# A change to a kernel

A Trainium2 kernel in Tile. Each change is traced through the code before it is run; then its result is given, and at the end why.

## The inputs

From the reference program:

~~~python
D_MODEL = 1024
BATCH = 1
SEQ = 256
DEPTH = 2
CHUNK = 64
N_A = DEPTH // 2
N_B = DEPTH - N_A
N_DENSE = (DEPTH + 1) // 2
N_MOE = DEPTH // 2
GMLP_CHUNK = 128
A_FFN = 6 * D_MODEL
A_HALF = A_FFN // 2
A_GROUPS = 8
A_GROUP_DIM = A_HALF // A_GROUPS
B_HEAD_DIM = 64
B_HEADS = D_MODEL // B_HEAD_DIM
Q_BLOCK = 128
D_FF = ((8 * D_MODEL // 3 + 255) // 256) * 256
N_EXPERTS = 8
TOP_K = 2
D_EXPERT = 7 * D_MODEL // 2
RMS_EPS = 1e-6
NEG_INF = -1e30
kernel_name = "yoco_gmlp_fox_moe_trunk"
_drawn_inputs = setup_inputs
def setup_inputs(seed: int = 0) -> dict:
    key = jax.random.key(seed)
    ks = jax.random.split(key, 24)
    def dense(k, shape, fan_in, s=1.0):
        return jax.random.normal(k, shape, jnp.float32) * (s * fan_in ** -0.5)
    def gain(k, shape):
        return 1.0 + 0.02 * jax.random.normal(k, shape, jnp.float32)
    return {
        "x": jax.random.normal(ks[0], (BATCH, SEQ, D_MODEL), jnp.float32),
        "a_norm_g": gain(ks[1], (N_A, D_MODEL)),
        "a_w_in": dense(ks[2], (N_A, D_MODEL, A_FFN), D_MODEL),
        "a_v_norm_g": gain(ks[3], (N_A, A_HALF)),
        "a_w_spatial": dense(ks[4], (N_A, A_GROUPS, GMLP_CHUNK, GMLP_CHUNK), GMLP_CHUNK, 0.5),
        "a_b_spatial": 1.0 + 0.1 * jax.random.normal(ks[5], (N_A, A_GROUPS, GMLP_CHUNK), jnp.float32),
        "a_w_out": dense(ks[6], (N_A, A_HALF, D_MODEL), A_HALF),
        "f_norm_g": gain(ks[7], (N_DENSE, D_MODEL)),
        "f_w_in": dense(ks[8], (N_DENSE, D_MODEL, 2 * D_FF), D_MODEL),
        "f_w_out": dense(ks[9], (N_DENSE, D_FF, D_MODEL), D_FF),
        "kv_norm_g": gain(ks[10], (D_MODEL,)),
        "kv_w": dense(ks[11], (D_MODEL, 2 * D_MODEL + B_HEADS), D_MODEL),
        "kv_b_f": 4.0 + 0.1 * jax.random.normal(ks[12], (B_HEADS,), jnp.float32),
        "k_norm_g": gain(ks[13], (B_HEAD_DIM,)),
        "b_norm_g": gain(ks[14], (N_B, D_MODEL)),
        "b_w_in": dense(ks[15], (N_B, D_MODEL, 2 * D_MODEL), D_MODEL),
        "q_norm_g": gain(ks[16], (N_B, B_HEAD_DIM)),
        "b_w_out": dense(ks[17], (N_B, D_MODEL, D_MODEL), D_MODEL),
        "m_norm_g": gain(ks[18], (N_MOE, D_MODEL)),
        "m_w_router": dense(ks[19], (N_MOE, D_MODEL, N_EXPERTS), D_MODEL),
        "m_w_in": dense(ks[20], (N_MOE, N_EXPERTS, D_MODEL, 2 * D_EXPERT), D_MODEL),
        "m_w_out": dense(ks[21], (N_MOE, N_EXPERTS, D_EXPERT, D_MODEL), D_EXPERT),
    }
def setup_inputs(seed=0):
    import zlib
    import numpy as np
    out = dict(_drawn_inputs(seed))
    spreads = {}
    factors = {'a_v_norm_g': 3.438,
     'kv_norm_g': 8.0,
     'kv_b_f': 3.807,
     'k_norm_g': 5.066,
     'b_norm_g': 4.507,
     'q_norm_g': 8.0,
     'm_norm_g': 2.68}
    for name, (base, spread) in spreads.items():
        noise = np.random.default_rng([zlib.crc32(name.encode()), seed]).standard_normal(out[name].shape)
        drawn = base * np.exp(spread * noise) if base else spread * noise
        out[name] = __import__('jax').numpy.asarray(drawn.astype(out[name].dtype))
    for name, factor in factors.items():
        out[name] = (out[name] * factor).astype(out[name].dtype)
    return out
~~~

## The kernel

This version passes the check below. Parts that the changes do not touch are left out, as marked.

~~~python
from contextlib import ExitStack
import numpy as np
import concourse.bacc as bacc
import concourse.bass as bass
import concourse.tile as tile
from concourse import mybir
from concourse._compat import with_exitstack
from concourse.bass_utils import run_bass_kernel_spmd
from concourse.masks import make_identity
F32 = mybir.dt.float32
F32R = mybir.dt.float32r
BF16 = mybir.dt.bfloat16
I32 = mybir.dt.int32
U32 = mybir.dt.uint32
AF = mybir.ActivationFunctionType
ALU = mybir.AluOpType
AX = mybir.AxisListType
P = 128
D = 1024
KT = D // P
T = 256
TT = T // P
A_HALF = 3072
GD = 384
NG = 8
D_FF = 2816
NF = D_FF // 256
NH = 16
HD = 64
NE = 8
D_EXP = 3584
NJ = D_EXP // 256
EPS = 1e-6
FAR = 1e30
HE = HD + 2
BIG = TT * NH * HE
UNIT = 2048
HALF = 1024
N_BIG = 14
N_PARTS = 6
MAGIC = float(0x5F3759DF)
class Stream:
    def __init__(self, nc, big, parts_pool, units, depth):
        self.nc, self.big, self.pool, self.units = nc, big, parts_pool, units
        self.raw, self.parts = [], []
        self.low = nc.vector
        self.next = self.col = 0
        self.set_depth(depth)
    def set_depth(self, depth):
        self.depth = depth
        self.fill()
    def fill(self):
        while len(self.raw) < self.depth and self.next < len(self.units):
            u = self.units[self.next]
            self.next += 1
            if callable(u):
                u()
                continue
            f = u.shape[1]
            t = self.big.tile([P, BIG], F32, name="w_raw", tag="big")
            self.nc.sync.dma_start(t[:, :f], u)
            self.raw.append((t, f))
    def split(self):
        rest = self.split_high()
        return bool(rest and rest())
    def split_high(self):
        if not self.raw:
            return None
        t, f = self.raw[0]
        n = f if f <= HALF else f // 2
        src = t[:, self.col : self.col + n]
        hi = self.pool.tile([P, HALF], F32R, name="w_hi", tag="hi")
        lo = self.pool.tile([P, HALF], F32R, name="w_lo", tag="lo")
        self.nc.scalar.copy(hi[:, :n], src)
        self.parts.append((hi[:, :n], lo[:, :n]))
        self.col += n
        done = self.col == f
        if done:
            self.raw.pop(0)
            self.col = 0
        def rest(low=None, fill=True):
            (low or self.low).tensor_sub(lo[:, :n], src, hi[:, :n].bitcast(F32))
            if done and fill:
                self.fill()
            return True
        return rest
    def ahead(self, held=0, limit=N_PARTS):
        while len(self.parts) < min(N_PARTS - held, limit) and self.split():
            pass
    def take(self, held=0, limit=N_PARTS):
        self.ahead(held + 1 if self.parts else held, limit)
        return self.parts.pop(0)
    def take_one(self):
        if not self.parts:
            self.split()
        return self.parts.pop(0)
def phase(nc, pool, size):
    nc.gpsimd.memset(pool.tile([P, size // 4], F32, name="phase"), 0.0)
@with_exitstack
def trunk(ctx: ExitStack, tc: tile.TileContext, a, out):
    nc = tc.nc
    ctx.enter_context(tc.manual_schedule())
    PS = bass.MemoryType.PSUM
    const = ctx.enter_context(tc.tile_pool(name="const", bufs=1))
    bigp = ctx.enter_context(tc.tile_pool(name="bigp", bufs=N_BIG))
    parts_pool = ctx.enter_context(tc.tile_pool(name="parts", bufs=N_PARTS))
    gains = ctx.enter_context(tc.tile_pool(name="gains", bufs=1))
    small = ctx.enter_context(tc.tile_pool(name="small", bufs=2))
    pads = ctx.enter_context(tc.tile_pool(name="pads", bufs=1))
    phase(nc, pads, 64)
    xnp = ctx.enter_context(tc.tile_pool(name="xnp", bufs=4))
    ps_mm = ctx.enter_context(tc.tile_pool(name="psmm", bufs=2, space=PS))
    ps_aux = ctx.enter_context(tc.tile_pool(name="psaux", bufs=2, space=PS))
    ps_acc = ctx.enter_context(tc.tile_pool(name="psacc", bufs=4, space=PS))
    def mm_bank():
        return ps_mm.tile([P, 512], F32, name="mm", tag="mm")
    def aux_bank():
        return ps_aux.tile([P, 512], F32, name="aux", tag="aux")
    def acc_bank():
        return ps_acc.tile([P, 512], F32, name="acc", tag="acc")
    def big(dt, name):
        return bigp.tile([P, BIG], dt, name=name, tag="big")
    def bigT(dt, name):
        return big(dt, name)[:, :UNIT].rearrange("p (k n) -> p k n", k=KT)
    def bigN(dt, name):
        return big(dt, name)[:, :UNIT].rearrange("p (t d) -> p t d", t=TT)
    def tok(t):
        return slice(t * P, (t + 1) * P)
    def mm3(o, x, w, start, stop):
        nc.tensor.matmul(o, x[0], w[0], start=start, stop=False)
        nc.tensor.matmul(o, x[0], w[1], start=False, stop=False)
        nc.tensor.matmul(o, x[1], w[0], start=False, stop=stop)
    side = []
    def pop_side(n=1):
        for _ in range(n):
            if side:
                side.pop(0)()
    gain = {}
    def gain_tile():
        return gains.tile([P, D], F32, name="gain", tag="gain")
    def load_gain(name, eng=nc.sync):
        g = gain_tile()
        eng.dma_start(g, a[name].partition_broadcast(P))
        gain[name] = g
    h = const.tile([P, TT, D], F32, name="h")
    g_a = const.tile([P, KT], F32, name="g_a")
# ... lines 147 to 151 left out
    pa = ga.enter_context(tc.tile_pool(name="pa", bufs=1))
    pb = ga.enter_context(tc.tile_pool(name="pb", bufs=2))
    def load_group(g):
        def go():
            gvs[g] = pb.tile([P, GD], F32, name="gv", tag="gv", bufs=1)
            nc.sync.dma_start(gvs[g], a["a_gv"][g * GD : (g + 1) * GD].partition_broadcast(P))
            wsps[g] = pb.tile([P, P], F32, name="wsp", tag="wsp", bufs=1)
            nc.sync.dma_start(wsps[g], a["a_sp"][g])
        return go
# ... lines 161 to 184 left out
    def moe_units(dense_first):
        r = []
        for s in range(NE * NJ):
            e, j = divmod(s, NJ)
            r += [a["m_in"][e, j, 0], a["m_in"][e, j, 1]]
            if dense_first and s == 2:
                r += [a["m_out"][0, 0]]
            if s > (1 if dense_first else 0):
                r += [a["m_out"][(s - 1) // NJ, (s - 1) % NJ]]
        last = a["m_out"][NE - 1, NJ - 1]
        r += [last[:, :HALF], last[:, HALF:]]
        return r
    units += moe_units(True)
    ws = Stream(nc, bigp, parts_pool, units, 6)
    iota_e = const.tile([P, NE], F32, name="iota_e")
    number = const.tile([P, TT], F32, name="number")
    ssh = const.tile([P, TT], F32, name="ssh")
    spare = const.tile([P, 1], F32, name="spare")
    ident = const.tile([P, P], F32, name="ident")
    make_identity(nc, ident)
    wr = const.tile([P, KT * NE], F32, name="wr")
    wr2 = const.tile([P, KT, 2 * NE], F32R, name="wr2")
    iota_1 = const.tile([P, T], F32, name="iota_1")
    for t, pattern, base, step in (
        (iota_e, [[1, NE]], 0, 0), (iota_1, [[1, T]], 1, 0), (number, [[P, TT]], 1, 1)
    ):
        nc.gpsimd.iota(t, pattern, base=base, channel_multiplier=step, allow_small_or_imprecise_dtypes=True)
    strict = const.tile([P, P], BF16, name="strict")
    ones = const.tile([P, P], BF16, name="ones")
    nc.gpsimd.memset(strict, 1.0)
    nc.gpsimd.memset(ones, 1.0)
    nc.gpsimd.affine_select(strict, strict, [[1, P]], ALU.is_gt, 0.0, base=0, channel_multiplier=-1)
    def router_weights():
        nc.gpsimd.dma_start(wr, a["wr"])
        wr3 = wr.rearrange("p (k n) -> p k n", k=KT)
        nc.scalar.copy(wr2[:, :, :NE], wr3)
        nc.vector.tensor_sub(wr2[:, :, NE:], wr3, wr2[:, :, :NE].bitcast(F32))
    def rsqrt(y, ss, scale, steps=False):
        n = ss.shape[1]
        v = small.tile([P, n], F32, name="rs_v", tag=f"v{n}")
        t = small.tile([P, n], F32, name="rs_t", tag=f"t{n}")
        todo = [
            lambda: nc.vector.tensor_scalar(v, ss, scale, EPS, ALU.mult, ALU.add),
            lambda: nc.vector.tensor_scalar(y.bitcast(I32), v.bitcast(I32), -0.5, MAGIC, ALU.mult, ALU.add),
            lambda: nc.vector.tensor_scalar(v, v, -0.5, None, op0=ALU.mult),
        ]
        def square_(c):
            nc.vector.scalar_tensor_tensor(t[:, c], y[:, c], v[:, c], y[:, c], ALU.mult, ALU.mult)
        def newton(c):
            nc.vector.scalar_tensor_tensor(y[:, c], t[:, c], 1.5, y[:, c], ALU.add, ALU.mult)
        for _ in range(3):
# ... lines 236 to 248 left out
    def square(t, room=None):
        sq = xn_tile() if room is None else room
        nc.scalar.activation(sq, h[:, t, :], AF.Square, accum_out=ssh[:, t : t + 1])
    def times_gain(xn, t, b, g):
        cs = slice(b * 512, (b + 1) * 512)
        nc.vector.tensor_mul(xn[:, cs], h[:, t, cs], g[:, cs])
    def xn_tile():
        return xnp.tile([P, D], F32, name="xn", tag="xn")
    def normed(t, r, g):
        xn = xn_tile()
        nc.vector.scalar_tensor_tensor(xn, h[:, t, :], r[:, t : t + 1], g, ALU.mult, ALU.mult)
        return xn
    def to_T_half(xn, t, x, b):
        pt = aux_bank().rearrange("p (k n) -> p k n", k=4)
        for k in range(4):
            nc.tensor.transpose(pt[:, k], xn[:, (4 * b + k) * P : (4 * b + k + 1) * P], ident)
        oh = x[0][:, 4 * b : 4 * b + 4, tok(t)]
        ol = x[1][:, 4 * b : 4 * b + 4, tok(t)]
        nc.scalar.copy(oh, pt)
        nc.vector.tensor_sub(ol, pt, oh.bitcast(F32))
    def to_T(xn, t, x):
        for b in range(2):
            to_T_half(xn, t, x, b)
    def pairT(name):
        return bigT(F32R, name + "h"), bigT(F32R, name + "l")
    def at(x, k, t):
        return x[0][:, k, tok(t)], x[1][:, k, tok(t)]
    def cols(w, c0, c1):
        return w[0][:, c0:c1], w[1][:, c0:c1]
    def natural(bank, x, n, evac, mid=None):
        ps = [bank() for _ in range(TT)]
        for q in range(4):
            w = ws.take()
            for t in range(TT):
                for k2 in range(2):
                    k = 2 * q + k2
                    mm3(ps[t][:, :n], at(x, k, t), cols(w, k2 * n, (k2 + 1) * n), k == 0, k == KT - 1)
            if mid is not None and q == 1:
                mid()
            pop_side()
        ws.ahead(1)
        for t in range(TT):
            evac(t, ps[t][:, :n])
    def some_k(ps, x, n, w, t, k0, k1):
        for k in range(k0, k1):
            if k // 2 == len(w):
                w.append(ws.take_one())
            c = k % 2 * n
            mm3(ps[t][:, :n], at(x, k, t), cols(w[k // 2], c, c + n), k == 0, k == KT - 1)
    def natural_first(bank, x, n, evac, halves):
        ps = [bank() for _ in range(TT)]
        w = []
        some_k(ps, x, n, w, 0, 0, 4)
        halves[0]()
        ws.split()
        some_k(ps, x, n, w, 0, 4, 8)
        halves[1]()
        ws.ahead(4)
        some_k(ps, x, n, w, 1, 0, 8)
        ws.ahead(1)
        for t in range(TT):
            evac(t, ps[t][:, :n])
    def last_out(part, w, acc, g, x, also=None):
        xn = [xn_tile() for _ in range(TT)]
        def add(t, b):
            hs = h[:, t, b * 512 : (b + 1) * 512]
            nc.vector.tensor_add(hs, hs, acc[t][b])
            times_gain(xn[t], t, b, g)
# ... lines 317 to 332 left out
    def idle():
        for _ in range(5):
            nc.tensor.matmul(nothing, zeros[:, :P], zeros, start=True, stop=True)
# ... lines 336 to 347 left out
        def hi(b):
            nc.scalar.copy(x[0][:, ks[b], tok(t)], xg[:, ks[b]])
        def lo(b, eng):
            eng.tensor_sub(x[1][:, ks[b], tok(t)], xg[:, ks[b]], x[0][:, ks[b], tok(t)].bitcast(F32))
# ... lines 352 to 362 left out
    bs = pa.tile([P, NG], F32, name="bs")
    nc.gpsimd.dma_start(bs, a["a_bs"])
    vbig = [big(F32, "v") for _ in range(4)]
    def vcol(t, c):
        o = ((c % 2) * TT + t) * GD
        return vbig[c // 2][:, o : o + GD]
    ssv = pa.tile([P, TT, NG], F32, name="ssv")
    rstd = None
    def norms():
        nonlocal rstd
        rstd = small.tile([P, TT], F32, name="rstd", tag="rstd")
        rsqrt(rstd, ssh, 1.0 / D)
    def warm(func):
        nc.scalar.activation(spare, spare, func)
    def evac_v(c):
        def go(t, ps):
            nc.scalar.activation(vcol(t, c), ps, AF.Gelu, scale=rstd[:, t : t + 1])
            junk = pb.tile([P, GD], F32, name="junk", tag="junk")
            nc.vector.scalar_tensor_tensor(
                junk, vcol(t, c), 1.0, vcol(t, c), ALU.mult, ALU.mult, accum_out=ssv[:, t, c : c + 1]
            )
        return go
    ps, w = [mm_bank() for _ in range(TT)], []
# ... lines 386 to 403 left out
    ss = pa.tile([P, TT], F32, name="ssum")
    rv = pa.tile([P, TT], F32, name="rv")
# ... lines 406 to 408 left out
    def out_a(g, k, w, t, bs=(0, 1)):
        for b in bs:
            mm3(acc[t][b], at(yT[g], k, t), cols(w, b * 512, (b + 1) * 512), g == 0 and k == 0, g == NG - 1 and k == 2)
    ready = {}
    def prepare(g):
# ... lines 414 to 417 left out
        todo = [(wsp, pb.tile([P, P], F32R, name="wsh", tag="wsh"), pb.tile([P, P], F32R, name="wsl", tag="wsl"))]
        v2 = big(F32R, "vs")
        for t in range(TT):
            vn = pb.tile([P, GD], F32, name="vn", tag="junk")
            nc.vector.scalar_tensor_tensor(vn, vcol(t, g), rv[:, t : t + 1], gv, ALU.mult, ALU.mult)
            todo.append((vn, *(v2[:, (2 * t + i) * GD : (2 * t + i + 1) * GD] for i in range(2))))
        for src, hi, _ in todo:
# ... lines 425 to 431 left out
    def gated(g):
        ut, sp = [], []
        def evac(t, ps):
            u = pb.tile([P, GD], F32, name="u", tag="u")
            nc.scalar.activation(u, ps, AF.Gelu, scale=rstd[:, t : t + 1])
            ut.append(u)
# ... lines 438 to 445 left out
    def transposed_a(g, ys):
        y2 = big(F32R, "y")[:, : 6 * T].rearrange("p (i k n) -> p i k n", i=2, k=3)
        yT[g] = y2[:, 0], y2[:, 1]
        for t in range(TT):
            pt = aux_bank()[:, : 3 * P].rearrange("p (k n) -> p k n", k=3)
            for k in range(3):
                nc.tensor.transpose(pt[:, k], ys[t][:, k * P : (k + 1) * P], ident)
            oh, ol = (y[:, :, tok(t)] for y in yT[g])
            nc.scalar.copy(oh, pt)
            nc.vector.tensor_sub(ol, pt, oh.bitcast(F32))
# ... lines 456 to 471 left out
    halves, _ = last_out(lambda k, w, t, b: out_a(NG - 1, k, w, t, (b,)), w, acc, gain["f_g"], x)
# ... lines 473 to 476 left out
    pb = gf.enter_context(tc.tile_pool(name="fb", bufs=2))
    def swiglu_gate(pool, ps, r, s=None):
        if s is None:
            s = pool.tile([P, 256], F32, name="silu", tag="silu", bufs=1)
        g = pool.tile([P, 256], F32, name="glu", tag="glu")
        nc.scalar.activation(s, ps[:, 0:256], AF.Silu, scale=r)
        nc.vector.scalar_tensor_tensor(g, ps[:, 256:512], r, s, ALU.mult, ALU.mult)
        return g
    gT = {}
    def out_f(c, k, w, t, bs=(0, 1)):
        for b in bs:
            mm3(acc[t][b], at(gT[c], k, t), cols(w, b * 512, (b + 1) * 512), c == 0 and k == 0, c == NF - 1 and k == 1)
    def transposed_f(c, gs):
        gT[c] = (
            pb.tile([P, 2, T], F32R, name="gh", tag="gh"),
            pb.tile([P, 2, T], F32R, name="gl", tag="gl"),
        )
        pt = aux_bank().rearrange("p (k n) -> p k n", k=2)
        for t in range(TT):
            for k in range(2):
                nc.tensor.transpose(pt[:, k, tok(t)], gs[t][:, k * P : (k + 1) * P], ident)
        nc.scalar.copy(gT[c][0], pt)
        nc.vector.tensor_sub(gT[c][1], pt, gT[c][0].bitcast(F32))
    prev = []
    for c in range(NF):
        cur = []
        def evac(t, ps):
            cur.append(swiglu_gate(pb, ps, rstd[:, t : t + 1]))
        if c == 0:
            warm(AF.Silu)
            natural_first(acc_bank, x, 512, evac, [halves[0], lambda: [halves[1](), square(0), square(1), norms()]])
        else:
            natural(mm_bank, x, 512, evac, lambda: transposed_f(c - 1, prev))
            if c == 1:
                acc = [[acc_bank() for _ in range(2)] for _ in range(TT)]
            for k in range(2):
                w = ws.take()
                for t in range(TT):
                    out_f(c - 1, k, w, t)
                if k == 0 and c == NF - 1:
                    transposed_f(c, cur)
        prev = cur
        if c == NF - 3:
            ws.set_depth(4)
    w = {k: ws.take(held=k) for k in range(2)}
    ws.ahead(3)
    x = pairT("xkv")
    halves, _ = last_out(lambda k, w, t, b: out_f(NF - 1, k, w, t, (b,)), w, acc, gain["kv_g"], x)
# ... lines 525 to 527 left out
    pa = gb.enter_context(tc.tile_pool(name="ba", bufs=1))
    pb = gb.enter_context(tc.tile_pool(name="bb", bufs=2))
    p3 = gb.enter_context(tc.tile_pool(name="bc", bufs=3))
    gk = pa.tile([P, HD], F32, name="gk")
    gq = pa.tile([P, HD], F32, name="gq")
    bf = pa.tile([P, NH], F32, name="bf")
    phase(nc, pa, 64)
    wf = pa.tile([P, KT * NH], F32, name="wf")
    nc.gpsimd.dma_start(wf, a["wf"])
    nc.gpsimd.dma_start(gk, a["k_g"].partition_broadcast(P))
    nc.gpsimd.dma_start(gq, a["q_g"].partition_broadcast(P))
    nc.gpsimd.dma_start(bf, a["b_f"].partition_broadcast(P))
    u01 = pa.tile([P, TT, T], F32, name="u01")
    nc.gpsimd.memset(u01, 1.0)
    for t in range(TT):
        nc.gpsimd.affine_select(
            u01[:, t, :], u01[:, t, :], [[1, T]], ALU.is_ge, 0.0, base=-t * P, channel_multiplier=-1
        )
    mask = pa.tile([P, 3 * P], F32, name="mask")
    nc.gpsimd.memset(mask, 0.0)
    for c in (0, 2):
        m = mask[:, c * P : (c + 1) * P]
        nc.gpsimd.affine_select(m, m, [[-1, P]], ALU.is_ge, FAR, base=0, channel_multiplier=1)
    wfh = pa.tile([P, KT, NH], F32R, name="wfh")
    wfl = pa.tile([P, KT, NH], F32R, name="wfl")
    def into(dst, c, scaled):
        def go(t, ps):
            o = dst(t, c)
            ps = ps.rearrange("p (h d) -> p h d", d=HD)
            if scaled:
                nc.scalar.activation(o, ps, AF.Copy, scale=rstd[:, t : t + 1])
            else:
                nc.scalar.copy(o, ps)
        return go
    def head_norm(x, gain_, name):
        ss = pa.tile([P, TT * NH], F32, name=name + "ss")
        r = pa.tile([P, TT * NH], F32, name=name + "r")
        shape = [P, NH, HD]
        def heads(t):
            return x[:, t, :, 0:HD]
        def squares(t):
            sq = xnp.tile([P, D], F32, name="hsq", tag="xn").rearrange("p (h d) -> p h d", d=HD)
            nc.scalar.activation(sq, heads(t), AF.Square)
            nc.vector.tensor_reduce(ss[:, t * NH : (t + 1) * NH], sq, AX.X, ALU.add)
        def by_rstd(t):
            rt = r[:, t * NH : (t + 1) * NH]
            nc.vector.tensor_mul(heads(t), heads(t), rt[:, :, None].to_broadcast(shape))
        def by_gain(t):
            nc.vector.tensor_mul(heads(t), heads(t), gain_[:, None, :].to_broadcast(shape))
        return (
            [lambda t=t: squares(t) for t in range(TT)]
            + [lambda: rsqrt(r, ss, 1.0 / HD)]
            + [lambda t=t: by_rstd(t) for t in range(TT)]
            + [lambda t=t: by_gain(t) for t in range(TT)]
        )
    def heads(name):
        return big(F32, name).rearrange("p (t h d) -> p t h d", t=TT, d=HE)
    def part_of(x):
        return lambda t, c: x[:, t, 8 * c : 8 * c + 8, 0:HD]
    def heads_T(x, xT, hd, bank=aux_bank):
        pt = bank().rearrange("p (k n) -> p k n", k=2)
        for k in range(2):
            for t in range(TT):
                nc.tensor.transpose(pt[:HE, k, tok(t)], x[:, t, hd + k, :], ident)
        i = hd % KT
        nc.scalar.copy(xT[hd // KT][:HE, i : i + 2, :], pt[:HE])
    kn = heads("kn")
    natural_first(mm_bank, x, 512, into(part_of(kn), 0, True), [halves[0], lambda: [halves[1](), square(0), square(1), norms()]])
    xb = pairT("xb")
    xns = {}
    def b_norm(t):
        xns[t] = normed(t, rstd, gain["b_g"])
    fT = pa.tile([NH, T], F32, name="fT")
    def forget():
        wf3 = wf.rearrange("p (k n) -> p k n", k=KT)
        router_weights()
        nc.scalar.copy(wfh, wf3)
        nc.vector.tensor_sub(wfl, wf3, wfh.bitcast(F32))
        nc.vector.tensor_scalar(gq, gq, -(HD**-0.5), None, op0=ALU.mult)
    def forget_mm():
        pf = aux_bank()[:NH, :T]
        for k in range(KT):
            mm3(pf, (wfh[:, k], wfl[:, k]), (x[0][:, k], x[1][:, k]), k == 0, k == KT - 1)
        nc.vector.tensor_copy(fT, pf)
    def sm(name):
        return pa.tile([P, TT, NH], F32, name=name)
    z, e1, s1, s2, q1, lf = sm("z"), sm("e1"), sm("s1"), sm("s2"), sm("q1"), sm("lf")
    def forget_z():
        pz = aux_bank()[:, : TT * NH].rearrange("p (t n) -> p t n", t=TT)
        for t in range(TT):
            nc.tensor.transpose(pz[:, t], fT[:, tok(t)], ident[:NH, :NH])
            nc.vector.scalar_tensor_tensor(z[:, t], pz[:, t], rstd[:, t : t + 1], bf, ALU.mult, ALU.add)
        nc.vector.scalar_tensor_tensor(e1, z, -1.0, z, ALU.mult, ALU.max)
        nc.scalar.activation(e1, e1, AF.Exp, scale=-1.0)
    def forget_log():
        nc.vector.tensor_scalar(s1, e1, 2.0, None, op0=ALU.add)
        nc.vector.reciprocal(s1, s1)
        nc.vector.tensor_mul(s1, s1, e1)
        nc.vector.tensor_mul(s2, s1, s1)
        nc.vector.tensor_scalar(q1, s2, 1.0 / 15, None, op0=ALU.mult)
        for n in (13, 11, 9, 7, 5, 3):
            nc.vector.scalar_tensor_tensor(q1, q1, 1.0 / n, s2, ALU.add, ALU.mult)
        nc.vector.scalar_tensor_tensor(q1, q1, 1.0, s1, ALU.add, ALU.mult)
        nc.vector.tensor_scalar(z, z, 0.0, None, op0=ALU.min)
        nc.vector.scalar_tensor_tensor(lf, q1, -2.0, z, ALU.mult, ALU.add)
    def forget_sum():
        pc = aux_bank()[:, : TT * NH].rearrange("p (t n) -> p t n", t=TT)
        nc.tensor.matmul(pc[:, 0], u01[:, 0, 0:P], lf[:, 0], start=True, stop=True)
        for t in range(TT):
            nc.tensor.matmul(pc[:, 1], u01[:, t, P:T], lf[:, t], start=t == 0, stop=t == TT - 1)
        nc.vector.tensor_scalar(qn[:, :, :, HD], pc, -1.0, None, op0=ALU.mult)
        nc.vector.tensor_copy(kn[:, :, :, HD + 1], pc)
    def both(*fs):
        return lambda: [f() for f in fs]
    side += [
        lambda: b_norm(0),
        both(lambda: b_norm(1), lambda: to_T(xns[0], 0, xb)),
        both(lambda: to_T(xns[1], 1, xb), forget),
        forget_mm,
    ]
    natural(acc_bank, x, 512, into(part_of(kn), 1, True))
    side += head_norm(kn, gk, "k")
    side.insert(2, forget_z)
    side.insert(4, forget_log)
    load_gain("m_g")
    qn = heads("qn")
    nc.gpsimd.memset(qn[:, :, :, HD + 1], 1.0)
    nc.gpsimd.memset(kn[:, :, :, HD], 1.0)
    natural(mm_bank, xb, 512, into(part_of(qn), 0, False))
    side += [forget_sum]
    natural(acc_bank, xb, 512, into(part_of(qn), 1, False))
    ws.set_depth(3)
    kT = [bigT(F32, "kT") for _ in range(2)]
    qpieces = head_norm(qn, gq, "q")
    kpieces = [lambda i=i: heads_T(kn, kT, i) for i in range(0, NH, 2)]
    side += [both(q, *kpieces[i : i + 2]) for q, i in zip(qpieces[:4], range(0, 8, 2))] + qpieces[4:]
    vn = bigN(F32, "vn")
    v_into = [
        into(lambda t, c: vn[:, t, c * 512 : (c + 1) * 512].rearrange("p (h d) -> p h d", d=HD), c, True)
        for c in range(2)
    ]
    natural(mm_bank, x, 512, v_into[0])
    gateT = bigT(F32, "gateT")
    qT = [bigT(F32, "qT") for _ in range(2)]
    todo = list(range(0, NH, 2))
    for db in range(KT):
        w = ws.take()
        pg = acc_bank()[:, :T]
        for k in range(KT):
            mm3(pg, cols(w, k * P, (k + 1) * P), (xb[0][:, k], xb[1][:, k]), k == 0, k == KT - 1)
        nc.scalar.activation(gateT[:, db, :], pg, AF.Sigmoid)
        if side:
            pop_side()
        else:
            heads_T(qn, qT, todo.pop(0))
    warm(AF.Exp)
    og = (bigT(F32R, "ogh"), bigT(F32R, "ogl"))
    ws.set_depth(4)
    work = big(F32, "work")
    def ring(i):
        return work[:, i * 3 * P : (i + 1) * 3 * P]
    blocks = ((0, slice(0, P)), (1, slice(P, 3 * P)))
    def scores(hd):
        ps = aux_bank()[:, : 3 * P]
        q, k = (x[hd // KT][:HE, hd % KT] for x in (qT, kT))
        for t, cs in blocks:
            nc.tensor.matmul(ps[:, cs], q[:, tok(t)], k[:, : (t + 1) * P], start=True, stop=True)
        return ps
    def exps(hd, ps):
        pr = ring(hd % 3)
        mx = p3.tile([P, 2], F32, name="mx", tag="mx")
        dn = p3.tile([P, 2], F32, name="dn", tag="dn")
        for t, cs in blocks:
            nc.vector.tensor_tensor_reduce(
                out=pr[:, cs], in0=ps[:, cs], in1=mask[:, cs], scale=1.0, scalar=FAR,
                op0=ALU.add, op1=ALU.min, accum_out=mx[:, t : t + 1],
            )
        for t, cs in blocks:
            nc.scalar.activation(
                pr[:, cs], pr[:, cs], AF.Exp, bias=mx[:, t : t + 1], scale=-1.0, accum_out=dn[:, t : t + 1]
            )
        return pr, dn
    def probs(pr, dn):
        nc.vector.reciprocal(dn, dn)
        for t, cs in blocks:
            nc.vector.tensor_scalar(pr[:, cs], pr[:, cs], dn[:, t : t + 1], None, op0=ALU.mult)
    def probs_T(hd, pr):
        pt = mm_bank()[:, : 3 * P]
        for c in range(3):
            nc.tensor.transpose(pt[:, c * P : (c + 1) * P], pr[:, c * P : (c + 1) * P], ident)
        pT = ring(3 + hd % 2)
        nc.scalar.copy(pT, pt)
        return pT
    def values(i, po):
        pT = [pTs.pop(2 * i + r) for r in range(2)]
        for t, cs in ((0, slice(0, T)), (1, slice(T, 3 * P))):
            for r in range(2):
                hs = slice((2 * i + r) * HD, (2 * i + r + 1) * HD)
                o = po[r * HD : (r + 1) * HD, t * P : T]
                nc.tensor.matmul(o, vn[:, t, hs], pT[r][:, cs], start=t == 0, stop=t == 1, skip_group_check=True)
    def gated_values(i, po):
        o1 = pb.tile([P, T], F32, name="o1", tag="o1")
        nc.vector.tensor_mul(o1, po[:, :T], gateT[:, i, :])
        nc.gpsimd.tensor_copy(og[0][:, i, :], o1)
        nc.gpsimd.tensor_sub(og[1][:, i, :], o1, og[0][:, i, :].bitcast(F32))
    prs, pTs = {}, {}
    def attend(st):
        if st < NH:
            ps = scores(st)
        pair = 0 <= st - 3 < NH and st % 2 == 0
        if pair:
            po = acc_bank() if st < NH - 1 else aux_bank()
            values((st - 3) // 2, po)
        if 0 <= st - 2 < NH:
            pTs[st - 2] = probs_T(st - 2, prs.pop(st - 2)[0])
        if st < NH:
            prs[st] = exps(st, ps)
        if 0 <= st - 1 < NH:
            probs(*prs[st - 1])
        if pair:
            gated_values((st - 3) // 2, po)
    def last_values():
        ps = [acc_bank() for _ in range(TT)]
        for q in range(4):
            w = ws.take()
            for t in range(TT):
                for k2 in range(2):
                    k = 2 * q + k2
                    mm3(ps[t], at(x, k, t), cols(w, k2 * 512, (k2 + 1) * 512), k == 0, k == KT - 1)
                    if k == KT - 1:
                        v_into[1](t, ps[t])
                    yield
    ws.low = nc.gpsimd
    pieces = last_values()
    for st in range(NH - 1):
        attend(st)
        for _ in range(2 if st < 5 else 1):
            next(pieces, None)
        if todo:
            heads_T(qn, qT, todo.pop(0), acc_bank)
    acc = [[acc_bank() for _ in range(2)] for _ in range(TT)]
    def out_b(k, w, t, bs=(0, 1)):
        for b in bs:
            mm3(acc[t][b], at(og, k, t), cols(w, b * 512, (b + 1) * 512), k == 0, k == KT - 1)
    N_LAST = 3
    for k in range(KT - N_LAST):
        if k < 4:
            attend(NH - 1 + k)
        if k == 3:
            ws.low = nc.vector
            ws.set_depth(10)
        w = ws.take()
        for t in range(TT):
            out_b(k, w, t)
    w = {k: ws.take(held=k - KT + N_LAST) for k in range(KT - N_LAST, KT)}
    ws.ahead(N_LAST)
    xr = pairT("xr")
    xns = {}
    dram = ctx.enter_context(tc.tile_pool(name="dram", bufs=1, space=bass.MemoryType.DRAM))
    x_rows = dram.tile([T, D], F32, name="x_rows")
    def parts_of(xn, t):
        nc.gpsimd.dma_start(x_rows[tok(t), :], xn)
        hi = xnp.tile([P, D], F32R, name="xnh", tag="xn")
        square(t, hi)
        nc.scalar.copy(hi, xn)
        pool, tag = (gains, "gain") if t else (xnp, "xn")
        lo = pool.tile([P, D], F32R, name="xnl", tag=tag)
        nc.vector.tensor_sub(lo, xn, hi.bitcast(F32))
        xns[t] = hi, lo
    _, xn1 = last_out(lambda k, w, t, b: out_b(k, w, t, (b,)), w, acc, gain["m_g"], xr, parts_of)
    gb.close()
    ws.set_depth(11)
    pa = ctx.enter_context(tc.tile_pool(name="ma", bufs=1))
    pb = ctx.enter_context(tc.tile_pool(name="mb", bufs=2))
    phase(nc, pa, 32)
    gate = pa.tile([P, TT, NE], F32, name="gate")
    o1 = pa.tile([P, TT, NE], F32, name="o1m")
    chosen = pa.tile([P, TT, NE], BF16, name="chosen")
    slot = pa.tile([P, TT, NE], F32, name="slot")
    info = pa.tile([P, TT, NE, 6], F32R, name="info")
    most = pa.tile([P, 1], I32, name="most")
    l2 = pa.tile([P, TT, 2, NE], F32, name="l2")
    lg = pa.tile([P, TT, NE], F32, name="rlg")
    top = pa.tile([P, TT, 8], F32, name="top")
    idx = pa.tile([P, TT, 8], U32, name="idx")
    idf = pa.tile([P, TT, 8], F32, name="idf")
    ex = pa.tile([P, TT], F32, name="ex")
    p1 = pa.tile([P, TT], F32, name="p1")
    p2 = pa.tile([P, TT], F32, name="p2")
    mostf = pa.tile([P, 1], F32, name="mostf")
    rm = pa.tile([P, TT], F32, name="rm")
    rms = pa.tile([P, TT, 2], F32R, name="rms")
    r0 = pa.tile([P, 2], F32, name="r0")
    s2 = pa.tile([P, TT, 2], F32, name="s2")
    at_row = pa.tile([P, TT, 2], F32, name="at_row")
    fit = pa.tile([P, TT, 2], F32, name="fit")
    nil = pa.tile([P, 8], F32, name="nil")
    o1s = pa.tile([P, TT, NE], F32, name="o1s")
    place = [pa.tile([P, TT, 2], I32, name=f"place{i}") for i in range(2)]
# ... lines 827 to 830 left out
    def chunk0(t, k0, k1):
        some_k(ps0, xr, 512, w, t, k0, k1)
    root = rsqrt(rm, ssh, 1.0 / D, steps=True)
    def pop_root(n):
        for _ in range(min(n, len(root))):
            root.pop(0)()
    chunk0(0, 0, 4)
    to_T_half(xn1, 1, xr, 0)
# ... lines 839 to 847 left out
    lT = pb.tile([P, T], F32, name="lT", tag="put")[: 2 * NE]
# ... lines 849 to 904 left out
    LAST = NE - 1
    def places(base):
        zero = LAST * P
        sel, room, row = s2, fit, at_row
# ... lines 909 to 919 left out
    def experts(ws, base, before):
        rows_of = dram.tile([LAST * P + 1, D], F32, name=f"rows_of{base}")
        nc.gpsimd.dma_start(rows_of[LAST * P : LAST * P + 1, :].rearrange("o (p f) -> (o p) f", p=P), nil)
        got = {}
        slots = iota_1[:, base : base + P]
        pick, xgs, slot_gate, put, ys, ym, first = {}, {}, {}, {}, {}, {}, {}
        token, xr_, xes = {}, {}, {}
        def choose(p):
            pick[p] = pb.tile([P, TT, 2, P], F32R, name="pick", tag="pick", bufs=1)
            for t in range(TT):
                for r in range(2):
                    e = 2 * p + r
                    nc.vector.tensor_scalar(pick[p][:, t, r], slots, slot[:, t, e : e + 1], None, op0=ALU.is_equal)
        def gather(p, k, bank=aux_bank):
            if p not in xgs:
                xgs[p] = pairT("xg")
# ... lines 936 to 947 left out
        def choose_one(e):
            pick[e // 2] = pb.tile([P, TT, 2, P], F32R, name="pick", tag="pick", bufs=1)
            for t in range(TT):
                nc.vector.tensor_scalar(
                    pick[e // 2][:, t, e % 2], slots, slot[:, t, e : e + 1], None, op0=ALU.is_equal
                )
        def fetch_x(e):
            xr_[e] = big(F32, "xrow")
            nc.gpsimd.indirect_dma_start(
                out=xr_[e][:, :D],
                out_offset=None,
                in_=x_rows[:, :],
                in_offset=bass.IndirectOffsetOnAxis(ap=token[e], axis=0),
            )
        def turn_x(e, b):
            if b == 0:
                x2 = big(F32R, "xe")[:, :UNIT].rearrange("p (i k n) -> p i k n", i=2, k=KT)
                xes[e] = x2[:, 0], x2[:, 1]
            pt = aux_bank().rearrange("p (k n) -> p k n", k=4)
            for k in range(4):
                nc.tensor.transpose(pt[:, k], xr_[e][:, (4 * b + k) * P : (4 * b + k + 1) * P], ident)
            gh, gl = (g[:, 4 * b : 4 * b + 4] for g in xes[e])
            nc.scalar.copy(gh, pt)
            nc.vector.tensor_sub(gl, pt, gh.bitcast(F32))
        def slot_info(e):
# ... lines 973 to 975 left out
            si = pb.tile([P, 6], F32, name="si", tag="si")
            slot_gate[e] = pb.tile([P, 2], F32, name="sg", tag="sg")
            nc.vector.tensor_copy(si, ps)
            nc.vector.tensor_add(slot_gate[e], si[:, 0:2], si[:, 2:4])
            if e >= 2:
                token[e] = pb.tile([P, 1], I32, name="token", tag="token")
                nc.vector.tensor_scalar(token[e], si[:, 4:5], -1.0, 0.0, ALU.add, ALU.max)
            if e == LAST:
                put[e] = pb.tile([P, T], F32R, name="put", tag="put")
                nc.vector.tensor_scalar(put[e], iota_1, si[:, 4:5], None, op0=ALU.is_equal)
        def slot_rms():
            ps = aux_bank()[:, :2]
            for t in range(TT):
                nc.tensor.matmul(ps, pick[0][:, t, 0], rms[:, t], start=t == 0, stop=t == TT - 1)
            slot_gate[0] = r0
            nc.vector.tensor_reduce(slot_gate[0][:, 1:2], ps, AX.X, ALU.add)
        def in_parts(pt):
            gh = pb.tile([P, 2, P], F32R, name="mgh", tag="mgh")
            gl = pb.tile([P, 2, P], F32R, name="mgl", tag="mgl")
            nc.scalar.copy(gh, pt)
            nc.vector.tensor_sub(gl, pt, gh.bitcast(F32))
            return gh, gl
        def transposed_m(g):
            pt = aux_bank()[:, : 2 * P].rearrange("p (k n) -> p k n", k=2)
            for k in range(2):
                nc.tensor.transpose(pt[:, k], g[:, k * P : (k + 1) * P], ident)
            return in_parts(pt)
        def weighted(e, acc, b):
            r = slot_gate[e][:, 0:1]
            if b == 0:
                ym[e] = big(F32R, "ym")
            yh, yl = (ym[e][:, i * 512 : (i + 1) * 512] for i in (b, 2 + b))
            nc.scalar.activation(yh, acc[b], AF.Copy, scale=r)
            nc.vector.scalar_tensor_tensor(yl, acc[b], r, yh.bitcast(F32), ALU.mult, ALU.subtract)
            ys[e, b] = yh, yl
        def stored(e, b, acc):
            cs = slice(b * 512, (b + 1) * 512)
            if b == 0:
                ym[e] = big(F32, "yr")
            nc.scalar.activation(ym[e][:, cs], acc[b], AF.Copy, scale=slot_gate[e][:, 0:1])
            nc.scalar.dma_start(rows_of[e * P : (e + 1) * P, cs], ym[e][:, cs])
        def fetch(t, i):
            if i == 0:
                got[t] = big(F32, "got")
            nc.gpsimd.indirect_dma_start(
                out=got[t][:, i * D : (i + 1) * D],
                out_offset=None,
                in_=rows_of[:, :],
                in_offset=bass.IndirectOffsetOnAxis(ap=place[base // P][:, t, i : i + 1], axis=0),
            )
        def add_got(t, i):
            nc.vector.tensor_add(h[:, t, :], h[:, t, :], got[t][:, i * D : (i + 1) * D])
        def scatter(e, b, t, final):
            cs = slice(b * 512, (b + 1) * 512)
            ps = mm_bank() if final and b else aux_bank()
            for i, y in enumerate(ys[e, b]):
                nc.tensor.matmul(ps, put[e][:, tok(t)], y, start=i == 0, stop=i == 1)
            nc.vector.tensor_add(h[:, t, cs], h[:, t, cs], ps)
            if final:
                nc.sync.dma_start(out[tok(t), cs], h[:, t, cs])
        def leave(e, acc, final):
            if not final:
                r = [lambda b=b: stored(e, b, acc) for b in range(2)]
                if e == LAST - 1:
                    ti = [(t, i) for t in range(TT) for i in range(2)]
                    r += [lambda t=t, i=i: fetch(t, i) for t, i in ti]
                    r += [lambda: None] * 8
                    r += [lambda t=t, i=i: add_got(t, i) for t, i in ti]
                return r
            return [lambda b=b: weighted(e, acc, b) for b in range(2)] + [
                lambda b=b, t=t: scatter(e, b, t, final) for b in range(2) for t in range(TT)
            ]
        def out_m(e, j, acc, g):
            last = j == NJ - 1
            w = [ws.take(held=1 if k == 1 and last else 0) if last else None for k in range(2)]
            order = [(k, b) for b in range(2) for k in range(2)] if last else [(k, b) for k in range(2) for b in range(2)]
            for k, b in order:
                if w[k] is None:
                    w[k] = ws.take()
                mm3(acc[b], (g[0][:, k], g[1][:, k]), cols(w[k], b * 512, (b + 1) * 512), j == 0 and k == 0, last and k == 1)
                if b == 1 and not last:
                    pop_side()
        def first_g():
            room = xnp.tile([P, D], F32R, name="g0", tag="xn")
            gs = [swiglu_gate(pb, ps0[t], rm[:, t : t + 1], pb.tile([P, T], F32, name="silu2", tag="put")) for t in range(TT)]
            for t in range(TT):
                first[t] = [room[:, (2 * t + i) * 256 : (2 * t + i + 1) * 256] for i in range(2)]
                nc.scalar.copy(first[t][0], gs[t])
            for t in range(TT):
                nc.vector.tensor_sub(first[t][1], gs[t], first[t][0].bitcast(F32))
        def first_rows():
            pt = aux_bank().rearrange("p (k n) -> p k n", k=2)
            for k in range(2):
                for t in range(TT):
                    rhs = pick[0][:, t].rearrange("p r n -> p (r n)")
                    for i in range(2):
                        lhs = first[t][i][:, k * P : (k + 1) * P]
                        nc.tensor.matmul(pt[:, k], lhs, rhs, start=t + i == 0, stop=t + i == 2)
            return in_parts(pt[:, :, :P])
# ... lines 1075 to 1144 left out
def kernel(**inputs):
    arrays = layouts(inputs)
    nc = bacc.Bacc("TRN2", target_bir_lowering=False, num_devices=1)
    aps = {}
    for name, x in arrays.items():
        aps[name] = nc.dram_tensor("in_" + name, x.shape, mybir.dt.from_np(x.dtype), kind="ExternalInput").ap()
    out = nc.dram_tensor("out", (T, D), F32, kind="ExternalOutput").ap()
    with tile.TileContext(nc) as tc:
        trunk(tc, aps, out)
    r = run_bass_kernel_spmd(nc, [{"in_" + n: x for n, x in arrays.items()}], core_ids=[0])
    return r.results[0]["out"].reshape(1, T, D)
# ... lines 1156 to 1158 left out
    def k_chunks(w, nc_, n):
        w = w.reshape(2, 4, P, nc_, n).transpose(3, 0, 2, 1, 4)
        return c(w).reshape(nc_, 2, P, 4 * n)
    def ab_chunks(w, f):
        n = f // 256
        w = w.reshape(2, 4, P, 2, n, 256).transpose(4, 0, 2, 1, 3, 5)
        return c(w).reshape(n, 2, P, 4 * 512)
    def rows(w, k):
        return c(w.reshape(-1, k, P, D).transpose(0, 2, 1, 3)).reshape(-1, P, k * D)
# ... lines 1168 to 1194 left out
~~~

## The check

Each version is built for the chip and then run in the instruction-level simulator with its race detector on. The run must end, and the outputs must be finite and agree with the reference within bounds. A version can fail by a data race, a semaphore race, a deadlock, NaN or inf, wrong values, a read of memory that it has not written, or a refusal by the build. The simulator fills memory that was never written with NaN and refuses most reads of bytes that still belong to an earlier tile. Tile gives a tile its slot at its first write; tiles of one tag take their slots in the order in which the code first writes them, while other ready work may be reordered; a deadlock over slots is found when the kernel is built.

## Change 1, to the kernel above

~~~diff
--- before.py
+++ after.py
@@ -32,9 +32,8 @@
 NJ = D_EXP // 256
 EPS = 1e-6
 FAR = 1e30
-HE = HD + 2
-BIG = TT * NH * HE
 UNIT = 2048
+BIG = UNIT
 HALF = 1024
 N_BIG = 14
 N_PARTS = 6
@@ -112,6 +111,7 @@
     ps_mm = ctx.enter_context(tc.tile_pool(name="psmm", bufs=2, space=PS))
     ps_aux = ctx.enter_context(tc.tile_pool(name="psaux", bufs=2, space=PS))
     ps_acc = ctx.enter_context(tc.tile_pool(name="psacc", bufs=4, space=PS))
+    dram = ctx.enter_context(tc.tile_pool(name="dram", bufs=1, space=bass.MemoryType.DRAM))
     def mm_bank():
         return ps_mm.tile([P, 512], F32, name="mm", tag="mm")
     def aux_bank():
@@ -543,11 +543,6 @@
         nc.gpsimd.affine_select(
             u01[:, t, :], u01[:, t, :], [[1, T]], ALU.is_ge, 0.0, base=-t * P, channel_multiplier=-1
         )
-    mask = pa.tile([P, 3 * P], F32, name="mask")
-    nc.gpsimd.memset(mask, 0.0)
-    for c in (0, 2):
-        m = mask[:, c * P : (c + 1) * P]
-        nc.gpsimd.affine_select(m, m, [[-1, P]], ALU.is_ge, FAR, base=0, channel_multiplier=1)
     wfh = pa.tile([P, KT, NH], F32R, name="wfh")
     wfl = pa.tile([P, KT, NH], F32R, name="wfl")
     def into(dst, c, scaled):
@@ -581,16 +576,16 @@
             + [lambda t=t: by_gain(t) for t in range(TT)]
         )
     def heads(name):
-        return big(F32, name).rearrange("p (t h d) -> p t h d", t=TT, d=HE)
+        return big(F32, name)[:, :UNIT].rearrange("p (t h d) -> p t h d", t=TT, d=HD)
     def part_of(x):
         return lambda t, c: x[:, t, 8 * c : 8 * c + 8, 0:HD]
     def heads_T(x, xT, hd, bank=aux_bank):
         pt = bank().rearrange("p (k n) -> p k n", k=2)
         for k in range(2):
             for t in range(TT):
-                nc.tensor.transpose(pt[:HE, k, tok(t)], x[:, t, hd + k, :], ident)
-        i = hd % KT
-        nc.scalar.copy(xT[hd // KT][:HE, i : i + 2, :], pt[:HE])
+                two = x[:, t, hd + 2 * k : hd + 2 * k + 2, :].rearrange("p h d -> p (h d)")
+                nc.tensor.transpose(pt[:, k, tok(t)], two, ident)
+        nc.scalar.copy(xT[:, hd // 2 : hd // 2 + 2, :], pt)
     kn = heads("kn")
     natural_first(mm_bank, x, 512, into(part_of(kn), 0, True), [halves[0], lambda: [halves[1](), square(0), square(1), norms()]])
     xb = pairT("xb")
@@ -630,13 +625,30 @@
         nc.vector.scalar_tensor_tensor(q1, q1, 1.0, s1, ALU.add, ALU.mult)
         nc.vector.tensor_scalar(z, z, 0.0, None, op0=ALU.min)
         nc.vector.scalar_tensor_tensor(lf, q1, -2.0, z, ALU.mult, ALU.add)
+    cT = pa.tile([NH, T], F32, name="cT")
+    c_rows = dram.tile([NH, T], F32, name="c_rows")
+    decay = []
     def forget_sum():
-        pc = aux_bank()[:, : TT * NH].rearrange("p (t n) -> p t n", t=TT)
-        nc.tensor.matmul(pc[:, 0], u01[:, 0, 0:P], lf[:, 0], start=True, stop=True)
-        for t in range(TT):
-            nc.tensor.matmul(pc[:, 1], u01[:, t, P:T], lf[:, t], start=t == 0, stop=t == TT - 1)
-        nc.vector.tensor_scalar(qn[:, :, :, HD], pc, -1.0, None, op0=ALU.mult)
-        nc.vector.tensor_copy(kn[:, :, :, HD + 1], pc)
+        pc = aux_bank()[:NH, :T]
+        nc.tensor.matmul(pc, lf[:, 0], u01[:, 0, :], start=True, stop=False)
+        nc.tensor.matmul(pc[:, P:T], lf[:, 1], u01[:, 1, P:T], start=False, stop=True)
+        nc.vector.tensor_copy(cT, pc)
+        nc.gpsimd.dma_start(c_rows, cT)
+    def spread_decay():
+        for i in range(2):
+            d = big(F32, "decay")
+            nc.gpsimd.dma_start(d[:, :UNIT], c_rows[8 * i : 8 * i + 8, :].rearrange("h t -> (h t)").partition_broadcast(P))
+            decay.append(d[:, :UNIT].rearrange("p (h t) -> p h t", h=8))
+        for d in decay:
+            later = d[:, :, P:T]
+            nc.gpsimd.affine_select(later, later, [[0, 8], [-1, P]], ALU.is_ge, FAR, base=0, channel_multiplier=1)
+    firsts = {}
+    def first_block(hd):
+        if hd < NH:
+            firsts[hd] = p3.tile([P, P], F32, name="m0", tag="m0")
+            nc.gpsimd.affine_select(
+                firsts[hd], decay[hd // 8][:, hd % 8, 0:P], [[-1, P]], ALU.is_ge, FAR, base=0, channel_multiplier=1
+            )
     def both(*fs):
         return lambda: [f() for f in fs]
     side += [
@@ -651,16 +663,13 @@
     side.insert(4, forget_log)
     load_gain("m_g")
     qn = heads("qn")
-    nc.gpsimd.memset(qn[:, :, :, HD + 1], 1.0)
-    nc.gpsimd.memset(kn[:, :, :, HD], 1.0)
     natural(mm_bank, xb, 512, into(part_of(qn), 0, False))
-    side += [forget_sum]
+    side += [forget_sum, spread_decay]
     natural(acc_bank, xb, 512, into(part_of(qn), 1, False))
     ws.set_depth(3)
-    kT = [bigT(F32, "kT") for _ in range(2)]
+    kT = bigT(F32, "kT")
     qpieces = head_norm(qn, gq, "q")
-    kpieces = [lambda i=i: heads_T(kn, kT, i) for i in range(0, NH, 2)]
-    side += [both(q, *kpieces[i : i + 2]) for q, i in zip(qpieces[:4], range(0, 8, 2))] + qpieces[4:]
+    side += [both(q, lambda i=i: heads_T(kn, kT, i)) for q, i in zip(qpieces[:4], range(0, NH, 4))] + qpieces[4:]
     vn = bigN(F32, "vn")
     v_into = [
         into(lambda t, c: vn[:, t, c * 512 : (c + 1) * 512].rearrange("p (h d) -> p h d", d=HD), c, True)
@@ -668,8 +677,8 @@
     ]
     natural(mm_bank, x, 512, v_into[0])
     gateT = bigT(F32, "gateT")
-    qT = [bigT(F32, "qT") for _ in range(2)]
-    todo = list(range(0, NH, 2))
+    qT = bigT(F32, "qT")
+    todo = list(range(0, NH, 4))
     for db in range(KT):
         w = ws.take()
         pg = acc_bank()[:, :T]
@@ -678,30 +687,33 @@
         nc.scalar.activation(gateT[:, db, :], pg, AF.Sigmoid)
         if side:
             pop_side()
-        else:
+        elif todo:
             heads_T(qn, qT, todo.pop(0))
     warm(AF.Exp)
+    for hd in range(2):
+        first_block(hd)
     og = (bigT(F32R, "ogh"), bigT(F32R, "ogl"))
-    ws.set_depth(4)
     work = big(F32, "work")
     def ring(i):
         return work[:, i * 3 * P : (i + 1) * 3 * P]
     blocks = ((0, slice(0, P)), (1, slice(P, 3 * P)))
-    def scores(hd):
-        ps = aux_bank()[:, : 3 * P]
-        q, k = (x[hd // KT][:HE, hd % KT] for x in (qT, kT))
+    def scores(i):
+        ps = [aux_bank()[:, : 3 * P] for _ in range(2)]
         for t, cs in blocks:
-            nc.tensor.matmul(ps[:, cs], q[:, tok(t)], k[:, : (t + 1) * P], start=True, stop=True)
+            for r in range(2):
+                rs = slice(r * HD, (r + 1) * HD)
+                nc.tensor.matmul(ps[r][:, cs], qT[rs, i, tok(t)], kT[rs, i, : (t + 1) * P], start=True, stop=True)
         return ps
     def exps(hd, ps):
         pr = ring(hd % 3)
         mx = p3.tile([P, 2], F32, name="mx", tag="mx")
         dn = p3.tile([P, 2], F32, name="dn", tag="dn")
-        for t, cs in blocks:
+        for (t, cs), bias in zip(blocks, (firsts.pop(hd), decay[hd // 8][:, hd % 8, :])):
             nc.vector.tensor_tensor_reduce(
-                out=pr[:, cs], in0=ps[:, cs], in1=mask[:, cs], scale=1.0, scalar=FAR,
+                out=pr[:, cs], in0=ps[:, cs], in1=bias, scale=1.0, scalar=FAR,
                 op0=ALU.add, op1=ALU.min, accum_out=mx[:, t : t + 1],
             )
+        first_block(hd + 2)
         for t, cs in blocks:
             nc.scalar.activation(
                 pr[:, cs], pr[:, cs], AF.Exp, bias=mx[:, t : t + 1], scale=-1.0, accum_out=dn[:, t : t + 1]
@@ -730,10 +742,10 @@
         nc.vector.tensor_mul(o1, po[:, :T], gateT[:, i, :])
         nc.gpsimd.tensor_copy(og[0][:, i, :], o1)
         nc.gpsimd.tensor_sub(og[1][:, i, :], o1, og[0][:, i, :].bitcast(F32))
-    prs, pTs = {}, {}
+    prs, pTs, pss = {}, {}, {}
     def attend(st):
-        if st < NH:
-            ps = scores(st)
+        if st < NH and st % 2 == 0:
+            pss[st], pss[st + 1] = scores(st // 2)
         pair = 0 <= st - 3 < NH and st % 2 == 0
         if pair:
             po = acc_bank() if st < NH - 1 else aux_bank()
@@ -741,7 +753,7 @@
         if 0 <= st - 2 < NH:
             pTs[st - 2] = probs_T(st - 2, prs.pop(st - 2)[0])
         if st < NH:
-            prs[st] = exps(st, ps)
+            prs[st] = exps(st, pss.pop(st))
         if 0 <= st - 1 < NH:
             probs(*prs[st - 1])
         if pair:
@@ -783,7 +795,6 @@
     ws.ahead(N_LAST)
     xr = pairT("xr")
     xns = {}
-    dram = ctx.enter_context(tc.tile_pool(name="dram", bufs=1, space=bass.MemoryType.DRAM))
     x_rows = dram.tile([T, D], F32, name="x_rows")
     def parts_of(xn, t):
         nc.gpsimd.dma_start(x_rows[tok(t), :], xn)
~~~

### Trace

1. The hunks, in order.
- `HE` goes; `BIG` falls from 2112 to 2048 columns, tag "big".
- The `dram` pool opens earlier; the last hunk drops the old opening.
- `mask` is removed from `pa`.
- `heads` uses d=64; `heads_T` transposes two heads per block, four per aux or acc bank, into one `xT`.
- New `cT` [16,256], DRAM `c_rows`, two "big" tiles `decay`, tag "m0" in `p3` (3 slots); `forget_sum` is rewritten.
- Two memsets go; `spread_decay` joins `side`; `kT` and `qT` become one tile each; `todo` has 4 entries.
- `ws.set_depth(4)` goes; `scores` takes two aux banks per pair; `exps` reads `firsts` and `decay`; `attend` holds `pss`.

2. Does everything fit `BIG` = 2048? `vbig` ends at (1·2+1)·384+384 = 1536, `v2` at 1536, `y2` at 1536, `work` at ring(4) = 5·384 = 1920, `got` and `ym` at 2048. Printed units are at most 2048 wide; `layouts` and the unit list are left out. Each slot loses 256 bytes, 3584 over 14. `mask` returns 1536; `cT` adds 1024 and "m0" 3·512 = 1536. Net space falls by 2560 bytes per partition.

3. The arithmetic. Before, the extra rows gave −qk − c_q + c_k with the contents as written (q row 64 is −c against 1, q row 65 is 1 against c). Now `exps` forms −qk + c_k. The c_q term is constant along a row, and `mx` is the row minimum subtracted in Exp(−pr + mx), so it cancels. `c` is a sum of 256 log-sigmoids with bias near 15.2, so magnitudes stay moderate and fp32 rounding is small.

4. `forget_sum`. The first matmul is lf[:,0]ᵀ [16×128] times u01[:,0,:] [128×256]; u01[p,0,j] = 1 for j ≥ p, so columns 0–127 get the prefix sums and 128–255 the whole first block. The second adds lf[:,1] with u01[p,1,j] = 1 for j−128 ≥ p on columns 128–255. The Trainium skill, page "PSUM — Partial Sum Buffer", states that a matmul without the first flag adds where the written bit is set; the first matmul set columns 0–255 of quadrant 0. The sum is right. `stop=True` covers only half the columns, and that page gives the last flag no effect on the chip. Whether the check objects is not shown; `values` uses `skip_group_check=True` for its partial groups, which marks a risk here.

5. `decay`. `c_rows` is written by `dma_start(c_rows, cT)` and read by the broadcast DMA; it is a pool tile, so Tile places the wait. Rows 8i..8i+7 are contiguous, 2048 elements. The select on `d[:, :, P:T]` keeps p − j ≥ 0 and fills FAR: the causal mask for queries 128–255 against keys 128–255, with keys 0–127 untouched. `first_block` masks columns 0–127 into a separate "m0" tile for queries 0–127. Widths: block 0 is 128 against `firsts`, block 1 is 256 against `decay[..][:, hd % 8, :]`. GpSimd touches SBUF only.

6. When do the side pieces run? The K second-half `natural` pops the first four. Nine are then queued: sq0, sq1, forget_z, rsqrt, forget_log, rstd0, rstd1, gain0, gain1. The first Q `natural` pops four. The second pops forget_log, rstd0, rstd1, gain0, leaving gain1, forget_sum, spread_decay. Seven q pieces follow, 10 in all. The V `natural` pops gain1, forget_sum, spread_decay and both(q0, kT 0), so `kn` is fully normed before its first transpose. Six remain: db 0–2 finish `kT` (heads 4, 8, 12), db 3–5 finish `qn`, db 6 and 7 run `heads_T` for 0 and 4. Entries 8 and 12 run after attend(0) and attend(1); pair 4 is first read at st = 8. `decay` is filled before `first_block(0)`.

7. `heads_T` indices. For hd = 12, k = 1: heads 14–15, written to `xT[:, 6:8, :]`. Pair i holds head 2i on partitions 0–63 and 2i+1 on 64–127, which is what `rs` selects. Both operands start at partition 0 or 64. The two row tiles write `ps[0]` and `ps[1]`, two live tiles and so two banks, as the PSUM page's warning on row tiles requires.

8. The "m0" slots. Tiles 0 and 1 come first; exps(0) reads 0 and creates 2; exps(1) reads 1 and creates 3, which needs the slot of 0, already read. exps(14) and exps(15) create none. At most three are live.

9. The aux banks, two slots. attend(0) takes both; exps(0) frees one, exps(1) in attend(1) the other. attend(2) needs both: freed by VectorE work issued earlier. Between them `heads_T` uses `acc_bank` and `probs_T` uses `mm_bank`. attend(14) takes both, exps(14) frees one, attend(15) runs exps(15). Pair steps are 4, 6, …, 18; only st = 16 and 18 take `aux_bank`, after exps(15). No aux request falls while both are held.

10. Does VectorE wait on something behind it? exps(1) needs "m0" tile 1 and `ring(1)`, first use. exps(3) writes ring(0), read by probs_T(0) in attend(2), earlier. GpSimd's `first_block(hd+2)` waits on exps(hd−1), issued earlier; `ws.low` subtractions on GpSimd wait on ScalarE copies issued before them. All waits point backward. The acc banks: `last_values` holds two through st = 11 (10 pieces by st = 4, the 16th at st = 10), with `po` and `heads_T` short-lived in the other two, as the counts allow.

11. The 14 "big" slots. At `spread_decay`: x 2, xb 2, kn, qn, raw at most 3, decay 2 = 11; `vn` and `kT` follow, 13. `gateT` at db 0 makes 14, with `kn` still live. `kn` is released after db 2, giving 13; `qT` at db 6 makes 14. Raw tiles at depth 3 are replaced one for one: `fill` follows the last read of the finished tile. At the `set_depth(3)` call up to 4 raw remain, but the V `natural` drains one before `vn`. After db 7 `xb` frees 2, giving 12. `work` makes 13; `qn` frees after attend(1), 12; `og` is first written at st = 4, 14: x 2, vn, gateT, kT, qT, decay 2, work, og 2, raw 3. This is why depth 4 went. `x` frees at st = 10. At `set_depth(10)`, after attend(18), only `og` and readers already issued remain. Leftover tiles from left-out lines are not visible; the old peak at db 6 (x 2, xb 2, qn, vn, kT 2, gateT, qT, raw 3 = 13, then 14 with the second `qT`) matches the same limit.

12. Removed blocks. The memsets fed only the dropped columns, and `mask` had `exps` as its only printed reader. No wait needed elsewhere goes with them.

13. Weighing. No certain fault was found. The tightest place is the "big" tag at exactly 14, at st = 4 closed by dropping `ws.set_depth(4)`. The riskiest new access is `decay` read through `c_rows`, closed by the pool-tile dependency and the order in step 6. An objection of the check to the half-width stop in step 4 remains possible. The version is expected to pass.

Verdict before the run: it passes the check (chance of passing: 66 in 100).

### Result

The version passed the check. It also gave the right result on a Trainium2 chip.

## Why change 1 passed

A near version deadlocked:

~~~text
DeadlockException: Deadlock detected!
Tile ogl_4523 (needed by I-4678, InstTensorTensor from kernel.py::745) is waiting for a slot of tag 'big' of pool 'bigp' (bufs=14); all of that tag's slots are held by decay_4173, decay_4175, gateT_4216, kT_4117, ogh_4522, qT_4217, vn_4120, w_raw_4410, w_raw_4479, w_raw_4524, w_raw_4614, work_4526, xkvh_3580, xkvl_3581.
Tile aux_4774 (needed by I-4776, InstMatmult from kernel.py::706) is waiting for a slot of tag 'aux' (without tag= or offset=, a tile's tag is its name) of pool 'psaux' (bufs=2); all of that tag's slots are held by aux_4711, aux_4773.
[cut]
~~~

From that version to this one:

~~~diff
--- before.py
+++ after.py
@@ -694,5 +694,4 @@
         first_block(hd)
     og = (bigT(F32R, "ogh"), bigT(F32R, "ogl"))
-    ws.set_depth(4)
     work = big(F32, "work")
     def ring(i):
~~~

The change holds at the 14 slots of tag "big". It adds two `decay` tiles that live into the attention loop and merges `kT` and `qT` into one tile each. When `gated_values` first writes `og[1]`, the live tiles are `x` 2, `vn`, `gateT`, `kT`, `qT`, `decay` 2, `work` and `og[0]`: 10, plus the stream's raw tiles. With the depth left at `ws.set_depth(3)` that is 13, and `og[1]` takes slot 14.

The near version kept `ws.set_depth(4)` after the `og` line. Its message lists those 10 tiles and four `w_raw` tiles as holding all 14 slots, while ogl_4523, needed by I-4678, likely the `nc.gpsimd.tensor_sub(og[1][:, i, :], ...)`, waits for a slot. A raw tile is likely freed only after its `ws.low` subtraction, which by then runs on GpSimd behind that waiting instruction; the cut message does not print this link. The wait for 'aux' by I-4776 likely follows from the same stall.

The rule comes from the message and the order of the code: a tile's first write needs a free slot of its tag, and when all are held, some holder's last reader must not stand behind it. The kernel before the change also had `ws.set_depth(4)`, with `kT` 2 and `qT` 2; by the code the second `qT` is first written after attend(1), when `qn` is still live.

The trace in hindsight. Step 11 decided it: its 14 at st = 4 with three raw tiles matches the message's list with `ogl` in place of one `w_raw`. Loose in its order: step 11, "At `spread_decay` ... decay 2 = 11; `vn` and `kT` follow": `vn` is first written by the evacuation after the pops, so the order is `kT`, then `vn`; the sum 13 stands. False: step 11, old peak "14 with the second `qT`": that tile is written only after attend(1), beside `work`, with `xb` freed. Step 10, "the 16th at st = 10" holds: 10 + 6. False: step 10, "holds two through st = 11": `last_values` evacuates its two banks with its 14th and 16th pieces, at st = 8 and st = 10. The pass settles step 4's doubt on the half-width `stop=True`. Steps 2 and 11 rested on left-out unit lists and earlier tiles.

To carry over. When a change adds long-lived tiles to a tag shared with a prefetching weight stream, count the live tiles of that tag at each later first write, with the stream at its set depth. If the count including the new tile exceeds `bufs`, some holder's last reader must be able to run before that write.
